# A change to a kernel

A Trainium2 kernel in raw Bass for eight cores. Each change is traced through the code before it is run; then its result is given, and at the end why.

## The inputs

From the reference program:

~~~python
D_MODEL = 2048
BATCH = 1
SEQ = 8192
DEPTH = 1
DEC_BATCH = 128
DEC_SEQ = 8
PAST_LEN = 8192
HEAD_DIM = 64
N_Q_HEADS = 16
N_KV_HEADS = 4
GROUP = N_Q_HEADS // N_KV_HEADS
ATTN_WIDTH = N_Q_HEADS * HEAD_DIM
KV_WIDTH = N_KV_HEADS * HEAD_DIM
WINDOW = 128
BLOCK = 128
CONV_CH = D_MODEL // 2
CONV_WIDTH = 31
D_FF = 256 * (-(-8 * D_MODEL // (3 * 256)))
ROPE_THETA = 10000.0
LN_EPS = 1e-5
ALPHA = (2 * DEPTH) ** 0.25
BETA = (8 * DEPTH) ** -0.25
ATTN_SCALE = HEAD_DIM ** -0.5
NEG = -1e30
N_IN = ATTN_WIDTH + 2 * KV_WIDTH + 2 * CONV_CH + 2 * D_MODEL
SPLITS = tuple(np.cumsum([ATTN_WIDTH, KV_WIDTH, KV_WIDTH, CONV_CH, CONV_CH, D_MODEL]).tolist())
def setup_inputs(seed: int = 0) -> dict:
    key = jax.random.key(seed)
    ks = jax.random.split(key, 26)
    nbuf = min(WINDOW, PAST_LEN)
    f32 = jnp.float32
    def nrm(k, shape, scale):
        return jax.random.normal(k, shape, f32) * scale
    return {
        "x_prompt": nrm(ks[0], (BATCH, SEQ, D_MODEL), 1.0),
        "x_sample": nrm(ks[1], (DEC_BATCH, DEC_SEQ, D_MODEL), 1.0),
        "c_prompt": nrm(ks[2], (BATCH, D_MODEL), 1.0),
        "c_sample": nrm(ks[3], (DEC_BATCH, D_MODEL), 1.0),
        "cache_k_win": nrm(ks[4], (DEPTH, DEC_BATCH, nbuf, N_KV_HEADS, HEAD_DIM), 1.0),
        "cache_v_win": nrm(ks[5], (DEPTH, DEC_BATCH, nbuf, N_KV_HEADS, HEAD_DIM), 1.0),
        "state_conv": nrm(ks[6], (DEPTH, DEC_BATCH, CONV_WIDTH - 1, CONV_CH), 0.5),
        "w_ada": nrm(ks[7], (DEPTH, D_MODEL, 6 * D_MODEL), 0.5 * D_MODEL ** -0.5),
        "b_ada": nrm(ks[8], (DEPTH, 6 * D_MODEL), 0.1),
        "w_in": nrm(ks[9], (DEPTH, D_MODEL, N_IN), D_MODEL ** -0.5),
        "attn_sinks": nrm(ks[10], (DEPTH, N_Q_HEADS), 0.5),
        "w_dw": nrm(ks[11], (DEPTH, CONV_WIDTH, CONV_CH), CONV_WIDTH ** -0.5),
        "b_dw": nrm(ks[12], (DEPTH, CONV_CH), 0.01),
        "cn_gain": 1.0 + nrm(ks[13], (DEPTH, CONV_CH), 0.01),
        "cn_bias": nrm(ks[14], (DEPTH, CONV_CH), 0.01),
        "w_br_attn": nrm(ks[15], (DEPTH, ATTN_WIDTH, D_MODEL), BETA * ATTN_WIDTH ** -0.5),
        "w_br_conv": nrm(ks[16], (DEPTH, CONV_CH, D_MODEL), BETA * CONV_CH ** -0.5),
        "w_out": nrm(ks[17], (DEPTH, D_MODEL, D_MODEL), BETA * D_MODEL ** -0.5),
        "ln1_gain": 1.0 + nrm(ks[18], (DEPTH, D_MODEL), 0.01),
        "ln1_bias": nrm(ks[19], (DEPTH, D_MODEL), 0.01),
        "w_ffn_gate": nrm(ks[20], (DEPTH, D_MODEL, D_FF), D_MODEL ** -0.5),
        "w_ffn_up": nrm(ks[21], (DEPTH, D_MODEL, D_FF), D_MODEL ** -0.5),
        "w_ffn_down": nrm(ks[22], (DEPTH, D_FF, D_MODEL), BETA * D_FF ** -0.5),
        "ln2_gain": 1.0 + nrm(ks[23], (DEPTH, D_MODEL), 0.01),
        "ln2_bias": nrm(ks[24], (DEPTH, D_MODEL), 0.01),
    }
~~~

## The kernel

This version passes the check below. Parts that the changes do not touch are left out, as marked.

~~~python
import numpy as np
from contextlib import ExitStack
import concourse.bass as bass
import concourse.mybir as mybir
from concourse.bass_utils import run_bass_kernel_spmd
F32 = mybir.dt.float32
BF16 = mybir.dt.bfloat16
AF = mybir.ActivationFunctionType
ALU = mybir.AluOpType
AX = mybir.AxisListType
D = 2048
NCORE = 8
# ... lines 13 to 19 left out
GCH = [(96, 512), (512, 896), (896, 1280)]
KCH = [(0, 512), (512, 896), (896, 1280)]
FT = [(0, 16), (16, 32), (32, 44)]
TILES = [8, 0, 1, 2, 3, 4, 5, 6, 7]
ALL = (0, 1, 2, 3, 4, 5, 6, 7)
ATT = [("s", n, 0) for n in range(4)] + [("p", b, i) for b in range(8) for i in range(4)]
NU = len(ATT)
def start_order():
# ... lines 28 to 37 stand in the diff
    steps = [late[2 * n:2 * n + 2] for n in range(4)]
    late = late[8:]
    mixed = []
    for k in range(24):
        mixed += [conv[2 * k], conv[2 * k + 1], late[k]]
    for n in range(32):
        steps.append(mixed[72 * n // 32:72 * (n + 1) // 32])
# ... lines 45 to 53 left out
def ffn_units(th):
    lo, hi = FT[th]
    if th > 0:
        return [(j, c) for j in range(lo, hi) for c in range(3)]
    return [(0, 0), (0, 1), "T7", (1, 0), (1, 1), "T8", (0, 2), (1, 2)] + [(j, c) for j in range(2, hi) for c in range(3)]
def ring_order():
    out = [("ada", v, b) for kind, v, b in [x for x in start_order() if x[0] == "ada"]]
    out += [("glu", i) for i in range(8)] + [("k",), ("v",)] + [("q", i) for i in range(4)]
    for step in PIECES:
        out += [p for p in step if p[0] == "ada"]
    for kind, j in gate_order():
        if kind == "gate":
# ... lines 66 to 74 left out
FIDX = {item: k for k, item in enumerate([x for th in range(3) for x in ffn_units(th) if x not in ("T7", "T8")])}
SLOT = {key: n for n, key in enumerate(ORDER)}
class Flag:
# ... lines 78 to 84 left out
    def note(self, key):
        self.at[key] = self.n
class Landed:
# ... lines 88 to 94 left out
    def note(self, key):
        self.at[key] = self.n
# ... lines 97 to 99 left out
    def wait_ge(self, flag, key):
        value = flag.at[key] if self.final else flag.at.get(key, 0)
        if value > self.seen.get(id(flag), 0):
            self.seen[id(flag)] = value
            self.e.wait_ge(flag.sem, value)
# ... lines 105 to 107 left out
    def go(self, ins, key=None):
        self.flag.up(ins, key)
    def step(self, ins, key=None):
        if self.flag.n > 0:
            ins._wait_ge(self.flag.sem, self.flag.n)
        self.flag.up(ins, key)
def emit(nc, at, bank, final):
    def din(name, shape):
        return nc.dram_tensor(name, list(shape), F32, kind="ExternalInput").ap()
    def dout(name, shape):
        return nc.dram_tensor(name, list(shape), F32, kind="ExternalOutput").ap()
    def dtmp(name, shape):
        return nc.dram_tensor(name, list(shape), F32, kind="Internal").ap()
# ... lines 121 to 157 left out
    with ExitStack() as st:
# ... lines 159 to 162 left out
        def place(name, shape, dt, off):
            return nc.alloc_sbuf_tensor_at(name, list(shape), dt, offset=off)
        pe_done, act_done, dve_done = flag("pe_done"), flag("act_done"), flag("dve_done")
# ... lines 166 to 173 left out
        gf_out = [landed(f"gf{i}_out") for i in range(2)]
# ... lines 175 to 182 left out
        UT = TAB + 3072
        QO = UT + 40960
        GLU = QO + 18432
        GS = GLU + 16896
# ... lines 187 to 191 left out
        TM = MO + 1280
        YO = UT + 126976
        RING = YO + 36864
# ... lines 195 to 204 left out
        mod1 = small("mod1", [128, 2, 16, 17])
# ... lines 206 to 211 left out
        flg = small("flg", [128, 1])
# ... lines 213 to 225 left out
        uT = place("uT", [128, 16, 1280], BF16, UT)
        qT = place("qT", [128, 8, 1152], BF16, QO)
        gluT = place("gluT", [128, 8, 1056], BF16, GLU)
        gs = place("gs", [128, 8, 608], BF16, GS)
# ... lines 230 to 239 left out
        mk = place("mk", [128, 2, 256], BF16, MO)
        msc = place("msc", [128, 128], BF16, MO + 1024)
        zt0 = [place(f"zt0{i}", [128, D], BF16, TM + 4096 * i) for i in range(2)]
        P = [place(f"P{i}", [128, 4, 256], BF16, TM + 2048 * i) for i in range(2)]
        PT = place("PT", [128, 4, 2, 128], BF16, TM + 4096)
        Ob = place("Ob", [128, 256], BF16, TM + 6144)
        sq = [place(f"sq{i}", [128, 384], F32, TM + 6656 + 1536 * i) for i in range(2)]
# ... lines 247 to 254 stand in the diff
        msn = place("msn", [128, 16, 128], BF16, YO + 32768)
        qs = place("qs", [128, 2, 16, 32], BF16, YO)
        Y = place("Y", [128, 8, 3, 384], F32, YO)
        convT = place("convT", [128, 8, 1152], BF16, GLU)
        sg = [place(f"sg{i}", [128, 2, 1152], BF16, GS + 1536 + 4608 * i) for i in range(3)]
        mergedT = place("mergedT", [128, 9, 16, 128], BF16, YO)
        LATE = GS + 1536 + 3 * 4608
# ... lines 262 to 266 left out
        XS = [place("XS0", [128, D], F32, LATE + 24576), place("XS1", [128, D], F32, QO), place("XS2", [128, D], F32, QO + 8192)]
# ... lines 268 to 273 left out
        duR = place("duR", [128, 4096], BF16, YO)
        gain2 = place("gain2", [128, D], F32, YO + 8192)
        bias2 = place("bias2", [128, D], F32, YO + 16384)
        junk = place("junk", [128, D], BF16, YO + 24576)
        ring = [place(f"ring{i}", [128, 4096], BF16, RING + 8192 * i) for i in range(NRING)]
        def pool_program(e):
            pool = Lane(e, None, final)
            def load(*key):
                n = SLOT[key]
                if n >= NRING:
                    pool.wait_ge(pe_done, ("ring", n - NRING))
                    pool.wait_ge(ring_in[n % NRING], n - NRING)
                kind = key[0]
                if kind == "ada":
                    src = wa[key[1] * 8 + key[2]]
                elif kind == "glu":
                    src = w1[key[1]]
                elif kind == "k":
                    src = w1[8]
                elif kind == "v":
                    src = w1[9]
                elif kind == "q":
                    src = w1[10 + key[1]]
                elif kind == "gate":
                    src = wgt[key[1]]
                elif kind == "brw":
                    src = wbr[key[1]]
                elif kind == "wo":
                    src = wo[key[1]]
                elif kind == "gu":
                    src = w4[key[1]]
                elif kind == "dn":
# ... lines 306 to 310 left out
            for key in ORDER:
                load(*key)
                if key == ("glu", 0):
# ... lines 314 to 316 left out
                if key == ("glu", 2):
                    cache_in.up(e.dma_start(out=kcT[:], in_=kcTd.rearrange("p (a s c) -> p a s c", a=2, s=16)))
                if key == ("glu", 4):
                    cache_in.up(e.dma_start(out=vcb[:], in_=vcd.rearrange("p (s c) -> p s c", c=256)), "all")
                if key == ("glu", 6):
                    state_in.up(e.dma_start(out=gs[:, :, 0:480], in_=stTd), "all")
                if key == ("gate", 9):
                    pool.wait_ge(act_done, ("convT", 2, 7))
                    for k in range(3):
                        wo_in[k].up(e.dma_start(out=woR[k][:], in_=wo[k]), "all")
                if key == ("brw", 7):
                    pool.wait_ge(pe_done, ("gate", 15))
                    for k in range(3, 5):
                        wo_in[k].up(e.dma_start(out=woR[k][:], in_=wo[k]), "all")
                if key == ("gu", 36):
                    pool.wait_ge(pe_done, ("down", 1))
                    dx_in.up(e.dma_start(out=dxR[:], in_=w5[16]), "all")
            pool.wait_ge(pe_done, ("gu", 43))
            du_in.up(e.dma_start(out=duR[:], in_=w5[21]), "all")
        def sp_program(e):
            sp = Lane(e, None, final)
# ... lines 338 to 343 stand in the diff
                xs_in[t % 2].up(e.dma_start(out=xs[t % 2][:], in_=xin[t]), t)
                if t == 1:
                    const_in.up(e.dma_start(out=flg[:], in_=flagd))
                    const_in.up(e.dma_start(out=wdwT[:], in_=wdwd.rearrange("p (i w) -> p i w", w=31)))
                    const_in.up(e.dma_start(out=cvT[:], in_=cvd.rearrange("p (i w) -> p i w", w=3)))
                    const_in.up(e.dma_start(out=sink[:], in_=sinkd.rearrange("p (i w) -> p i w", w=4)), "all")
            rope_in.up(e.dma_start(out=rcos[:], in_=ropec))
# ... lines 351 to 356 left out
            for i8 in range(8):
                sp.wait_ge(dve_done, ("gf", i8))
                gf_out[i8 % 2].up(e.dma_start(out=cnew[i8], in_=gf[i8 % 2][:, 226:384]), i8)
            sp.wait_ge(dve_done, "kf")
            kv_out.up(e.dma_start(out=knew, in_=kf[:]))
            sp.wait_ge(act_done, "vf")
            kv_out.up(e.dma_start(out=vnew, in_=vf[:]), "all")
            for k in range(NBSL, 16 + NBSL):
                sp.wait_ge(dve_done, ("row", k - NBSL))
                c0 = ((k - NBSL) % 8) * 256
                row_out[(k - NBSL) % 2].up(e.dma_start(out=modD[(k - NBSL) // 8, :, c0:c0 + 256], in_=rowsb[(k - NBSL) % 2][:]), k - NBSL)
                if k < 16:
                    sp.wait_ge(bsl_in[k % NBSL], k - NBSL)
                    bias_slice(k)
            for k in range(2):
                sp.wait_ge(row_out[k], 14 + k)
            sp.wait_ge(act_done, ("convT", 2, 7))
            xres_in[0].up(e.dma_start(out=XS[0][:], in_=xin[9]), 0)
            sp.wait_ge(pe_done, ("gate", 15))
# ... lines 376 to 379 left out
            sp.wait_ge(pe_done, ("br", 15))
# ... lines 381 to 383 left out
            for p in range(9):
                sp.wait_ge(dve_done, ("x1", p))
                x1_out[p % 3].up(e.dma_start(out=x1D[TILES[p]], in_=XS[p % 3][:]), p)
                if p + 3 < 9:
                    sp.wait_ge(act_done, ("z1", p))
                    sp.wait_ge(x1_out[p % 3], p)
                    xres_in[p % 3].up(e.dma_start(out=XS[p % 3][:], in_=xin[TILES[p + 3] + 1]), p + 3)
            sp.wait_ge(act_done, ("z1", 8))
            sp.wait_ge(pe_done, ("T1", 8))
            for k in range(3):
                sp.wait_ge(x1_out[k], 6 + k)
            sp.wait_ge(pe_done, ("gu", 4))
# ... lines 396 to 398 left out
            for t in range(9):
                sp.wait_ge(pe_done, ("gu", 5 + t))
                xr_in[t].up(e.dma_start(out=XR[:, t, :], in_=x1D[t]), "all")
            sp.wait_ge(pe_done, ("gu", 20))
# ... lines 403 to 405 left out
            sp.wait_ge(du_in, "all")
            lng2_in.up(e.dma_start(out=gain2[:], in_=lngb[2:3, :].broadcast_to([128, D])))
            lng2_in.up(e.dma_start(out=bias2[:], in_=lngb[3:4, :].broadcast_to([128, D])), "all")
            for t in range(9):
                sp.wait_ge(dve_done, ("y", t))
                y_out.up(e.dma_start(out=y_main[t], in_=XR[:, t, :]), "all")
            sp.wait_ge(y_out, "all")
            sp.wait_ge(copy_out, "all")
            sp.wait_ge(kv_out, "all")
            sp.wait_ge(gf_out[0], 6)
            sp.wait_ge(gf_out[1], 7)
        def pe_program(e):
            pe = Lane(e, pe_done, final)
            cursor, holder = {}, {}
            def take(u, among=ALL):
# ... lines 421 to 423 left out
                if b in holder:
                    for reader in (act_done, dve_done):
                        if ("free", holder[b]) in reader.at:
                            pe.wait_ge(reader, ("free", holder[b]))
# ... lines 428 to 434 left out
            def release(*key):
                pe_done.note(("ring", SLOT[key]))
            def group(out, pairs, u=None):
                for i, (lhsT, rhs) in enumerate(pairs):
                    ins = e.matmul(out, lhsT=lhsT, rhs=rhs, start=(i == 0), stop=(i == len(pairs) - 1))
                if u is not None:
                    pe_done.up(ins, u)
            def ada_cols(v, b, among):
                r = slot("ada", v, b)[:].rearrange("p (k c) -> p k c", c=256)
                u = ("ada", v, b)
                p = ps[take(u, among)]
                for jj in range(2):
                    for kc in range(16):
                        ins = e.matmul(p[:, jj * 32:jj * 32 + 17], lhsT=r[:, kc, jj * 128:(jj + 1) * 128], rhs=csT[:, kc, :], start=(kc == 0), stop=(kc == 15))
                pe_done.up(ins, u)
                release("ada", v, b)
            def ada_rows(v, b, among):
                r = slot("ada", v, b)[:].rearrange("p (k c) -> p k c", c=256)
                u = ("ada", v, b)
                p = ps[take(u, among)]
                group(p[0:17, 0:256], [(csT[:, kc, :], r[:, kc, :]) for kc in range(16)], u)
                release("ada", v, b)
            def turn(u, ztile):
                for half in range(2):
                    b = take((*u, half))
                    pv = ps[b][:].bitcast(BF16).rearrange("p (k c) -> p k c", c=128)
                    for k8 in range(8):
                        kc = half * 8 + k8
                        ins = e.transpose(out=pv[:, k8, :], in_=ztile[:, kc * 128:(kc + 1) * 128], identity=identb[:])
                    pe_done.up(ins, (*u, half))
# ... lines 465 to 491 stand in the diff
            for t in range(10):
                u = ("v", t)
                p = ps[take(u)]
                group(p[:, 0:256], [(uT[:, kc, t * 128:(t + 1) * 128], r[:, kc, :]) for kc in range(16)], u)
            release("v")
            for i in range(4):
                proj("q", i, CH, (0, 1))
                release("q", i)
            def scores(n):
                kind, b, i = ATT[n]
                p = [ps[take(("S", n, h), (0, 1, 2, 3))] for h in range(4)]
                if kind == "p":
# ... lines 504 to 522 left out
                pe_done.up(ins, ("S", n))
            def turn_p(n):
                u = ("PT", n)
                pv = ps[take(u, (4,))][:].bitcast(BF16).rearrange("p (h k q) -> p h k q", h=4, k=2)
                pe.wait_ge(act_done, ("exp", n))
# ... lines 528 to 530 left out
                pe_done.up(ins, u)
            def values(n):
                kind, b, i = ATT[n]
                u = ("O", n)
                p = ps[take(u, (5,))]
                pe.wait_ge(act_done, ("free", ("PT", n)))
                for h in range(4):
                    if kind == "p":
# ... lines 539 to 547 left out
                pe_done.up(ins, u)
            def turn_o(n):
                kind, b, i = ATT[n]
                u = ("OT", n)
                pv = ps[take(u, (5,))][:].bitcast(BF16)
                if kind == "p":
# ... lines 554 to 559 left out
                pe_done.up(ins, u)
            def conv(i8, c, h):
# ... lines 562 to 569 left out
                for w in range(16 * h, 31 if h else 16):
                    ins = e.matmul(p[:, 0:npc], lhsT=diag[:, w, :], rhs=gluT[:, i8, c0 + w:c0 + w + npc], start=(w == 0), stop=(w == 30),
                                   skip_group_check=True)
                    if c == 2:
                        ins = e.matmul(p[:, 256:384], lhsT=diag[:, w, :], rhs=gs[:, i8, w * 16:w * 16 + 128], start=False, stop=(w == 30),
                                       skip_group_check=True)
                pe_done.up(ins, (*u, h))
# ... lines 577 to 579 left out
            pe.wait_ge(act_done, ("v", 9))
            pe.wait_ge(dve_done, "qs")
            scores(0)
            for n in range(NU):
# ... lines 584 to 586 left out
                if n > 0:
                    pe.wait_ge(dve_done, ("free", ("O", n - 1)))
                    turn_o(n - 1)
                for kind, *a in PIECES[n]:
                    if kind == "conv":
# ... lines 592 to 597 left out
            pe.wait_ge(dve_done, ("free", ("O", NU - 1)))
            turn_o(NU - 1)
            for kind, j in gate_order():
                if kind == "gate":
                    r = slot("gate", j)[:].rearrange("p (k c) -> p k c", c=256)
                    for w in range(2):
                        for c, (lo, hi) in enumerate(CH):
                            u = ("gate", j, w, c)
                            group(ps[take(u)][:, 0:384], [(r[:, kc, w * 128:(w + 1) * 128], uT[:, kc, lo:hi]) for kc in range(16)], u)
                    release("gate", j)
                    pe_done.note(("gate", j))
                    if j == 0:
                        pe.wait_ge(dve_done, "sums")
                        for c in range(3):
                            for w, src in ((0, ysum), (1, ysq)):
                                u = ("stat", c, w)
                                p = ps[take(u)]
                                pe_done.up(e.matmul(p[:, 0:384], lhsT=onesf[:], rhs=src[:, c, :], start=True, stop=True), u)
                else:
                    r = slot("brw", j // 2)[:].rearrange("p (j k c) -> p j k c", j=2, c=128)
                    pe.wait_ge(dve_done, ("free", ("OT", NU - 1)))
                    for c in range(3):
                        for w, src in ((0, qT), (1, convT)):
                            if w == 1:
                                pe.wait_ge(act_done, ("convT", c, 7))
                            u = ("br", j, c, w)
                            group(ps[take(u)][:, 0:384], [(r[:, j % 2, w * 8 + kc, :], src[:, kc, c * 384:(c + 1) * 384]) for kc in range(8)], u)
                    release("brw", j // 2)
                    pe_done.note(("br", j))
            def turn_x1(p):
                pe.wait_ge(act_done, ("z1", p))
                turn(("T1", p), zt5[p % 2])
            for p, t in enumerate(TILES):
                for n in range(4):
# ... lines 632 to 634 left out
                    for kc in range(16):
                        k = 2 * n + kc // 8
# ... lines 637 to 641 left out
                        ins = e.matmul(pp[:], lhsT=mergedT[:, t, kc, :], rhs=r[:, (kc % 8) * 512:(kc % 8 + 1) * 512], start=(kc == 0), stop=(kc == 15))
                    pe_done.up(ins, u)
                    if n == 1 and p >= 2:
                        turn_x1(p - 2)
            for k in range(5, 8):
                release("wo", k)
            for th in range(3):
                lo, hi = FT[th]
                for item in ffn_units(th):
                    if item in ("T7", "T8"):
                        turn_x1(int(item[1]))
                        continue
                    j, c = item
                    r = slot("gu", j)[:].rearrange("p (w k c) -> p w k c", w=2, c=128)
                    for t in range(3 * c, 3 * c + 3):
                        pe.wait_ge(dve_done, ("uT2", t, 0))
                        pe.wait_ge(dve_done if t == 8 else act_done, ("uT2", t, 1))
                    for w in range(2):
                        u = ("gu", j, c, w)
                        group(ps[take(u)][:, 0:384].rearrange("p (t c) -> p t c", t=3),
                              [(r[:, w, kc, :], mergedT[:, 3 * c:3 * c + 3, kc, :]) for kc in range(16)], u)
                    release("gu", j)
                    pe_done.note(("gu", j))
                if th < 2:
                    for n in range(4):
                        ra, rb = slot("dn", th, n, 0), slot("dn", th, n, 1)
                        for t in range(9):
                            u = ("dn", th, n, t)
                            pe.wait_ge(dve_done, ("hT", hi - 1, t // 3))
                            group(ps[take(u)][:], [(hT[:, kc, t * 128:(t + 1) * 128], (ra if kc < 8 else rb)[:, (kc % 8) * 512:(kc % 8 + 1) * 512])
                                                   for kc in range(16)], u)
                        release("dn", th, n, 0)
                        release("dn", th, n, 1)
                    pe_done.note(("down", th))
                else:
                    def last(u, p, kcs, n, t):
                        for kc in kcs:
                            k = kc // 2
# ... lines 680 to 684 left out
                            c0 = (kc % 2) * 2048 + n * 512
                            ins = e.matmul(p[:], lhsT=hT[:, kc, t * 128:(t + 1) * 128], rhs=r[:, c0:c0 + 512], start=(kc == 0), stop=(kc == 11))
                        if kcs[-1] == 11:
                            pe_done.up(ins, u)
# ... lines 689 to 698 left out
        def act_program(e):
            act = Lane(e, act_done, final)
            def psum(u):
                act.wait_ge(pe_done, u)
                return ps[bank.get(u, 0)]
            act.wait_ge(const_in, "all")
            act.go(e.activation(out=csT[:].rearrange("p k c -> p (k c)"), in_=craw[:], func=AF.Silu), "silu")
            def z0(t):
                act.wait_ge(dve_done, ("aggr", t))
                act.go(e.activation(out=rstd0[:, t % 2:t % 2 + 1], in_=mv[:, 1:2], func=AF.Sqrt, bias=eps_t[:, 0:1], scale=1.0), ("root", t))
                act.wait_ge(dve_done, ("nmr", t))
# ... lines 710 to 734 stand in the diff
                if t >= 8:
                    act.go(e.activation(out=vf[:, t - 8, :], in_=p[:, 0:256], func=AF.Copy), "vf")
                act.go(e.activation(out=vb[:, t, :], in_=p[:, 0:256], func=AF.Copy), ("free", u))
                act_done.note(("v", t))
            def exps(n):
                m = n % 2
                act.wait_ge(dve_done, ("negm", n))
                for h in range(4):
                    p = ps[bank.get(("S", n, h), 0)]
                    act.go(e.activation(out=P[m][:, h, :], in_=p[:, 0:256], func=AF.Exp, bias=sx[:, m, 1, h:h + 1], scale=0.125,
                                        accum_out=sx[:, m, 3, h:h + 1]), ("free", ("S", n, h)))
                act_done.note(("exp", n))
                act.go(e.activation(out=sx[:, m, 4, :], in_=sx[:, m, 2, :], func=AF.Exp), ("esk", n))
            def conv(i8, c):
                k = 3 * i8 + c
                act.wait_ge(pe_done, ("conv", i8, c, 1))
                if k == 0:
                    act.wait_ge(gf_out[0], 6)
                    act.wait_ge(gf_out[1], 7)
                p = ps[bank.get(("conv", i8, c), 0)]
                act.go(e.activation(out=Y[:, i8, c, :], in_=p[:, 0:384], func=AF.Identity, bias=cvT[:, i8, 0:1], scale=1.0), ("free", ("conv", i8, c)))
# ... lines 756 to 760 left out
            for n in range(NU):
                u = ("PT", n)
                p = psum(u)
                act.go(e.activation(out=PT[:].rearrange("p h k q -> p (h k q)"), in_=p[:].bitcast(BF16), func=AF.Copy), ("free", u))
                for i8, c in later:
                    conv(i8, c)
                later = [(a[0], a[1]) for kind, *a in PIECES[n] if kind == "conv" and a[2] == 1]
# ... lines 768 to 771 left out
            def gate(j):
                for w in range(2):
                    for c in range(3):
# ... lines 775 to 777 left out
                        p = psum(u)
                        act.go(e.activation(out=sg[j % 3][:, w, c * 384:(c + 1) * 384], in_=p[:, 0:384], func=AF.Sigmoid), ("free", u))
            for kind, j in gate_order():
                if kind == "gate":
# ... lines 782 to 807 left out
            def turned1(p):
# ... lines 809 to 812 left out
                pv = psum(u)[:].bitcast(BF16).rearrange("p (k c) -> p k c", c=128)
                for k8 in range(8):
                    kc = 8 + k8
                    act.go(e.activation(out=mergedT[:, t, kc, :], in_=pv[:, k8, :], func=AF.Identity, bias=mod2[:, 0, kc, 0:1], scale=mod2[:, 1, kc, 0:1]), ("free", u))
                act_done.note(("uT2", t, 1))
# ... lines 818 to 824 left out
            for th in range(3):
                for item in ffn_units(th):
                    if item in ("T7", "T8"):
                        turned1(int(item[1]))
                        continue
                    u = ("gu", *item, 0)
                    k = FIDX[item]
# ... lines 832 to 836 left out
                    p = psum(u)
                    act.go(e.activation(out=(tA if k % 2 == 0 else tB)[:], in_=p[:, 0:384], func=AF.Silu), ("free", u))
# ... lines 839 to 843 left out
        def dve_program(e):
            dve = Lane(e, dve_done, final)
            def psum(u):
                dve.wait_ge(pe_done, u)
                return ps[bank.get(u, 0)]
# ... lines 849 to 851 left out
            dve.go(e.tensor_scalar(out=bT[:, 1, :], in0=bT[:, 1, :], scalar1=1.0, scalar2=None, op0=ALU.add))
            dve.go(e.tensor_scalar(out=bT[:, 3, :], in0=bT[:, 3, :], scalar1=1.0, scalar2=None, op0=ALU.add), "bT")
            dve.go(e.tensor_scalar(out=nsink[:], in0=sink[:], scalar1=-1.0, scalar2=None, op0=ALU.mult))
            def ada_cols(v, b):
                u = ("ada", v, b)
                dst, src = (mod1, v) if v < 2 else (mod2, v - 3)
                p = psum(u)
                dve.go(e.tensor_tensor(out=dst[:, src, 2 * b:2 * b + 2, :], in0=p[:, 0:64].rearrange("p (j c) -> p j c", j=2)[:, :, 0:17],
                                       in1=bT[:, 2 * (v > 1) + src, 2 * b:2 * b + 2].unsqueeze(2).to_broadcast([128, 2, 17]), op=ALU.add), ("free", u))
            def turned0(t):
                u = ("T0", t, 1)
                p = psum(u)
                dve.go(e.tensor_copy(out=uT[:, 8:16, t * 128:(t + 1) * 128], in_=p[:].bitcast(BF16).rearrange("p (k c) -> p k c", c=128)), ("free", u))
            def stat(t):
                dve.wait_ge(xs_in[t % 2], t)
                dve.fence()
                for c in range(4):
                    dve.go(e.bn_stats(out=stats[:, c, :], in_=xs[t % 2][:, c * 512:(c + 1) * 512]))
                dve.step(e.bn_aggr(out=mv[:], in_=stats[:]), ("aggr", t))
                dve.wait_ge(act_done, ("root", t))
# ... lines 872 to 911 stand in the diff
                ua, ub = (name, i, c, 0), (name, i, c, 1)
                pa = psum(ua)
                dve.step(e.tensor_tensor(out=rt[0][:, 0:n], in0=pa[:, 0:n], in1=rcos[:, lo:hi], op=ALU.mult))
                dve.go(e.tensor_tensor(out=rt[1][:, 0:n], in0=pa[:, 0:n], in1=rsin[:, lo:hi], op=ALU.mult), ("free", ua))
                pb = psum(ub)
                dve.go(e.tensor_tensor(out=rt[2][:, 0:n], in0=pb[:, 0:n], in1=rsin[:, lo:hi], op=ALU.mult))
                dve.go(e.tensor_tensor(out=rt[3][:, 0:n], in0=pb[:, 0:n], in1=rcos[:, lo:hi], op=ALU.mult), ("free", ub))
                dve.step(e.tensor_tensor(out=dst_a, in0=rt[0][:, 0:n], in1=rt[2][:, 0:n], op=ALU.subtract))
                dve.go(e.tensor_tensor(out=dst_b, in0=rt[3][:, 0:n], in1=rt[1][:, 0:n], op=ALU.add), ("rope", name, i, c))
                if fp:
                    dve.go(e.tensor_tensor(out=kf[:, 0, :], in0=rt[0][:, n - 256:n], in1=rt[2][:, n - 256:n], op=ALU.subtract))
# ... lines 923 to 928 stand in the diff
            dve.fence()
            for ab in range(2):
                dve.go(e.tensor_copy(out=qs[:, ab, :, :].rearrange("p s (i t) -> p i t s", i=4),
                                     in_=qT[:, :, 1024:1152].rearrange("p (i a) (t s) -> p a i t s", a=2, s=16)[:, ab, :, :, :]), "qs")
            def biggest(n):
                m = n % 2
                dve.wait_ge(pe_done, ("S", n))
# ... lines 936 to 939 left out
                if n >= 2:
                    dve.wait_ge(act_done, ("esk", n - 2))
                dve.step(e.scalar_tensor_tensor(out=sx[:, m, 1, :], in0=sx[:, m, 0, :], scalar=-0.125, in1=nsink[:, i, :], op0=ALU.mult, op1=ALU.min))
                dve.step(e.tensor_tensor(out=sx[:, m, 2, :], in0=sx[:, m, 1, :], in1=sink[:, i, :], op=ALU.add), ("negm", n))
            def recip(n):
                m = n % 2
                dve.wait_ge(act_done, ("esk", n))
                dve.step(e.tensor_tensor(out=sx[:, m, 3, :], in0=sx[:, m, 3, :], in1=sx[:, m, 4, :], op=ALU.add))
                dve.step(e.reciprocal(out=sx[:, m, 5, :], in_=sx[:, m, 3, :]))
            def norm(n):
                u = ("O", n)
                p = psum(u)
                dve.step(e.tensor_tensor(out=Ob[:].rearrange("p (h d) -> p h d", h=4), in0=p[:, 0:256].rearrange("p (h d) -> p h d", h=4),
                                         in1=sx[:, n % 2, 5, :].unsqueeze(2).to_broadcast([128, 4, 64]), op=ALU.mult), ("free", u))
            def turned_o(n):
                kind, b, i = ATT[n]
                u = ("OT", n)
                pv = psum(u)[:].bitcast(BF16)
                if kind == "p":
                    dve.go(e.tensor_copy(out=qT[:, 2 * i:2 * i + 2, b * 128:(b + 1) * 128], in_=pv[:, 0:256].rearrange("p (g q) -> p g q", g=2)), ("free", u))
                else:
                    dst = qT[:, :, 1024:1152].rearrange("p (i g) (t s) -> p g i t s", g=2, s=16)
                    src = pv[:, 0:512].rearrange("p (h g x i t) -> p h g x i t", h=4, g=2, x=2, i=4)
                    for h in range(4):
                        for x in range(2):
                            half = slice(64 * x, 64 * x + 64)
                            for g in range(2):
                                dve.go(e.tensor_copy(out=dst[half, g, :, :, 4 * b + h], in_=src[half, h, g, x, :, :]), ("free", u))
            def sums(i8, c):
                k = 3 * i8 + c
                dve.wait_ge(act_done, ("sq", k))
# ... lines 971 to 973 left out
                else:
                    dve.step(e.tensor_tensor(out=ysum[:, c, :], in0=ysum[:, c, :], in1=Y[:, i8, c, :], op=ALU.add))
                    dve.go(e.tensor_tensor(out=ysq[:, c, :], in0=ysq[:, c, :], in1=sq[k % 2][:], op=ALU.add), ("sum", k))
            def diagonal(i8, h):
                lo, hi = (0, 16) if h == 0 else (16, 31)
                if i8 > 0:
                    dve.wait_ge(pe_done, ("conv", i8 - 1, 2, h))
                dve.go(e.tensor_tensor(out=diag[:, lo:hi, :], in0=identb[:].unsqueeze(1).to_broadcast([128, hi - lo, 128]),
                                       in1=wdwT[:, i8, lo:hi].unsqueeze(2).to_broadcast([128, hi - lo, 128]), op=ALU.mult), ("diag", i8, h))
# ... lines 983 to 991 left out
            for n in range(NU):
# ... lines 993 to 1001 left out
                for kind, *a in PIECES[n]:
                    if kind == "ada" and a[0] in (2, 5):
                        u = ("ada", *a)
# ... lines 1005 to 1007 left out
                        p = psum(u)
                        dve.go(e.tensor_tensor(out=rowsb[rows % 2][:], in0=p[0:17, 0:256], in1=bsl[rows % NBSL][:], op=ALU.add), ("free", u))
                        dve_done.note(("row", rows))
                        rows += 1
                    elif kind == "ada":
                        ada_cols(*a)
                    elif kind == "conv":
# ... lines 1015 to 1024 left out
            dve_done.note("sums")
            turned_o(NU - 1)
            for c in range(3):
                pm = psum(("stat", c, 0))
                dve.step(e.tensor_copy(out=cm[:, c, :], in_=pm[:, 0:384]), ("free", ("stat", c, 0)))
                dve.step(e.tensor_tensor(out=cr[:, c, :], in0=cm[:, c, :], in1=cm[:, c, :], op=ALU.mult))
                pq = psum(("stat", c, 1))
                dve.step(e.tensor_tensor(out=cr[:, c, :], in0=pq[:, 0:384], in1=cr[:, c, :], op=ALU.subtract), ("free", ("stat", c, 1)))
                dve_done.note(("cvar", c))
            for c in range(3):
                dve.wait_ge(act_done, ("croot", c))
                dve.go(e.reciprocal(out=cr[:, c, :], in_=cr[:, c, :]))
                for i8 in range(8):
                    dve.step(e.tensor_tensor(out=Y[:, i8, c, :], in0=Y[:, i8, c, :], in1=cm[:, c, :], op=ALU.subtract))
                    dve.step(e.tensor_tensor(out=Y[:, i8, c, :], in0=Y[:, i8, c, :], in1=cr[:, c, :], op=ALU.mult), ("cnorm", c, i8))
            dve.wait_ge(act_done, ("convT", 2, 7))
            for j in range(16):
                for c in range(3):
                    ua, uc = ("br", j, c, 0), ("br", j, c, 1)
                    pa = psum(ua)
                    dve.wait_ge(act_done, ("free", ("gate", j, 1, c)))
                    dve.step(e.tensor_tensor(out=tA[:], in0=pa[:, 0:384], in1=sg[j % 3][:, 0, c * 384:(c + 1) * 384], op=ALU.mult), ("free", ua))
                    pc = psum(uc)
                    dve.go(e.tensor_tensor(out=tB[:], in0=pc[:, 0:384], in1=sg[j % 3][:, 1, c * 384:(c + 1) * 384], op=ALU.mult), ("free", uc))
                    dve.step(e.tensor_tensor(out=mergedT[:, 3 * c:3 * c + 3, j, :], in0=tA[:].rearrange("p (t c) -> p t c", t=3),
                                             in1=tB[:].rearrange("p (t c) -> p t c", t=3), op=ALU.add), ("merged", j, c))
            def resid(u, n, G, X, col, first, key):
                p = psum(u)
                cs = slice(n * 512, (n + 1) * 512)
                dve.step(e.tensor_tensor(out=tW[:], in0=p[:], in1=G[:, cs], op=ALU.mult), ("free", u))
# ... lines 1055 to 1068 left out
            def before1(p):
                pp = p % 2
                dve.wait_ge(act_done, ("var1", p))
# ... lines 1072 to 1075 left out
            def before2(p):
                pp = p % 2
                dve.wait_ge(act_done, ("var2", p))
                root(pp, 8)
                dve.step(e.tensor_tensor(out=ln[:, pp, 9:10], in0=ln[:, pp, 5:6], in1=ln[:, pp, 8:9], op=ALU.mult), ("nmr2", p))
            def turned1(p):
                t = TILES[p]
                for half in range(2 if t == 8 else 1):
                    u = ("T1", p, half)
                    pv = psum(u)[:].bitcast(BF16).rearrange("p (k c) -> p k c", c=128)
                    for k8 in range(8):
                        kc = half * 8 + k8
# ... lines 1088 to 1113 left out
            def mult(j, c):
                k = FIDX[(j, c)]
                u = ("gu", j, c, 1)
                dve.wait_ge(act_done, ("free", ("gu", j, c, 0)))
                p = psum(u)
                jj = j % 16
                dve.go(e.tensor_tensor(out=hT[:, jj, c * 384:(c + 1) * 384], in0=p[:, 0:384], in1=(tA if k % 2 == 0 else tB)[:], op=ALU.mult), ("free", u))
                dve_done.note(("hT*", k))
                dve_done.note(("hT", j, c))
            for th in range(3):
                lo, hi = FT[th]
# ... lines 1125 to 1129 left out
                if th < 2:
                    if th == 0:
                        dve.wait_ge(g2_in, "all")
                    for n in range(4):
                        cs = slice(n * 512, (n + 1) * 512)
# ... lines 1135 to 1139 left out
                            dve.step(e.tensor_tensor(out=tW[:], in0=p[:], in1=(g2s if t == 8 else g2p)[:, cs], op=ALU.mult), ("free", u))
# ... lines 1141 to 1145 left out
            def after(t):
                pp = t % 2
                dve.wait_ge(act_done, ("var3", t))
# ... lines 1149 to 1184 left out
def kernel(x_prompt, x_sample, c_prompt, c_sample, cache_k_win, cache_v_win, state_conv,
# ... lines 1186 to 1192 left out
    glu = [np.concatenate([1536 + np.arange(i * 128, (i + 1) * 128), 2560 + np.arange(i * 128, (i + 1) * 128)]) for i in range(8)]
# ... lines 1194 to 1267 left out
    return tuple(np.ascontiguousarray(a).astype(np.float32) for a in out)
~~~

## The check

Each version is built for the chip and then run in the instruction-level simulator with its race detector on. The run must end, and the outputs must be finite and agree with the reference within bounds. A version can fail by a data race, a semaphore race, a deadlock, NaN or inf, wrong values, a read of memory that it has not written, or a refusal by the build. The simulator fills memory that was never written with NaN and refuses most reads of bytes that still belong to an earlier tile.

## Change 1, to the kernel above

~~~diff
--- before.py
+++ after.py
@@ -28,10 +28,15 @@
     out, t = [], 0
     for k in range(16):
         out.append(("ada", k % 2, k // 2))
-        while t < 10 and (t + 1) * 16 <= (k + 1) * 10:
+        if k in (3, 5, 7, 9):
             out.append(("T", t))
             t += 1
     return out
+def glu_order():
+    out = [("glu", 0, 0), ("glu", 1, 0), ("T", 4), ("T", 5), ("T", 6), ("glu", 2, 0), ("glu", 3, 0), ("glu", 0, 1), ("glu", 1, 1),
+           ("T", 7), ("T", 8), ("T", 9), ("glu", 2, 1), ("glu", 3, 1)]
+    return out + [("glu", i, 2) for i in range(4)] + [("glu", i, c) for i in range(4, 8) for c in range(3)]
+GIDX = {(i, c): k for k, (i, c) in enumerate([x[1:] for x in glu_order() if x[0] == "glu"])}
 def pieces():
     late = [("ada", 2, b) for b in range(8)] + [("ada", v, b) for b in range(8) for v in (3, 4)] + [("ada", 5, b) for b in range(8)]
     conv = [("conv", i8, c, h) for i8 in range(8) for c in range(3) for h in range(2)]
@@ -247,8 +252,8 @@
         cm = place("cm", [128, 3, 384], F32, TM)
         cr = place("cr", [128, 3, 384], F32, TM + 4608)
         xs = [place(f"xs{i}", [128, D], F32, YO + 8192 * i) for i in range(2)]
-        sgt = [place(f"sgt{i}", [128, 416], F32, YO + 1664 * i) for i in range(2)]
-        gf = [place(f"gf{i}", [128, 384], F32, YO + 3328 + 1536 * i) for i in range(2)]
+        sgt = [place(f"sgt{i}", [128, 416], F32, QO + 1664 * i) for i in range(2)]
+        gf = [place(f"gf{i}", [128, 384], F32, QO + 3328 + 1536 * i) for i in range(2)]
         rt = [place(f"rt{i}", [128, 512], F32, YO + 6400 + 2048 * i) for i in range(4)]
         kcT = place("kcT", [128, 2, 16, 128], BF16, YO + 16384)
         vcb = place("vcb", [128, 16, 256], BF16, YO + 24576)
@@ -338,6 +343,8 @@
             const_in.up(e.dma_start(out=craw[:], in_=cT))
             const_in.up(e.dma_start(out=bT[:], in_=badaT.rearrange("p (v c) -> p v c", v=4)))
             for t in range(10):
+                if t == 4:
+                    sp.wait_ge(pe_done, ("ada", 1, 5))
                 if t >= 2:
                     sp.wait_ge(act_done, ("z", t - 2))
                     sp.wait_ge(xs_in[t % 2], t - 2)
@@ -465,27 +472,34 @@
                 pe_done.note(u)
             pe.wait_ge(ident_in, "ident")
             pe.wait_ge(act_done, "silu")
+            def turn_x(t):
+                pe.wait_ge(act_done, ("z", t))
+                turn(("T0", t), zt0[t % 2])
             for item in start_order():
                 if item[0] == "ada":
                     ada_cols(item[1], item[2], ALL)
                 else:
-                    pe.wait_ge(act_done, ("z", item[1]))
-                    turn(("T0", item[1]), zt0[item[1] % 2])
-            def proj(name, i, chunks, ws):
+                    turn_x(item[1])
+            def proj(name, i, chunks, ws, cs=(0, 1, 2)):
                 r = slot(name, i) if i is not None else slot(name)
                 rv = r[:].rearrange("p (k c) -> p k c", c=256)
-                for c, (lo, hi) in enumerate(chunks):
+                for c in cs:
+                    lo, hi = chunks[c]
                     for w in ws:
                         u = (name, i, c, w)
                         p = ps[take(u)]
                         for kc in range(16):
-                            pe.wait_ge(dve_done, ("u", kc))
+                            pe.wait_ge(dve_done, ("u", c, kc))
                             ins = e.matmul(p[:, 0:hi - lo], lhsT=rv[:, kc, w * 128:(w + 1) * 128], rhs=uT[:, kc, lo:hi],
                                            start=(kc == 0), stop=(kc == 15))
                         pe_done.up(ins, u)
-            for i8 in range(8):
-                proj("glu", i8, GCH, (1, 0))
-                release("glu", i8)
+            for kind, *a in glu_order():
+                if kind == "T":
+                    turn_x(a[0])
+                else:
+                    proj("glu", a[0], GCH, (1, 0), (a[1],))
+                    if a[1] == 2:
+                        release("glu", a[0])
             proj("k", None, KCH, (0, 1))
             release("k")
             r = slot("v")[:].rearrange("p (k c) -> p k c", c=256)
@@ -710,25 +724,37 @@
                 if t >= 2:
                     act.wait_ge(pe_done, ("T0", t - 2))
                 act.go(e.activation(out=zt0[t % 2][:], in_=xs[t % 2][:], func=AF.Identity, bias=nmr0[:, t % 2:t % 2 + 1], scale=rstd0[:, t % 2:t % 2 + 1]), ("z", t))
+            def turned0(t):
+                u = ("T0", t, 0)
+                p = psum(u)
+                act.go(e.activation(out=uT[:, 0:8, t * 128:(t + 1) * 128], in_=p[:].bitcast(BF16).rearrange("p (k c) -> p k c", c=128), func=AF.Copy), ("free", u))
             z0(0)
             for item in start_order():
                 if item[0] == "T":
                     t = item[1]
-                    if t + 1 < 10:
+                    if t < 3:
                         z0(t + 1)
-                    u = ("T0", t, 0)
-                    p = psum(u)
-                    act.go(e.activation(out=uT[:, 0:8, t * 128:(t + 1) * 128], in_=p[:].bitcast(BF16).rearrange("p (k c) -> p k c", c=128), func=AF.Copy), ("free", u))
-            act_done.note("start")
-            for i8 in range(8):
-                for c, (lo, hi) in enumerate(GCH):
-                    u = ("glu", i8, c, 1)
-                    k = 3 * i8 + c
-                    p = psum(u)
-                    if k >= 2:
-                        act.wait_ge(dve_done, ("sgt", k - 2))
-                    act.go(e.activation(out=sgt[k % 2][:, 0:hi - lo], in_=p[:, 0:hi - lo], func=AF.Sigmoid), ("free", u))
-                    act_done.note(("sgt", k))
+                    turned0(t)
+            for kind, *a in glu_order():
+                if kind == "T":
+                    t = a[0]
+                    if t not in (6, 9):
+                        z0(t + 1)
+                    turned0(t)
+                    continue
+                i8, c = a
+                lo, hi = GCH[c]
+                k = GIDX[(i8, c)]
+                if (i8, c) in ((0, 0), (0, 1)):
+                    z0(4 if c == 0 else 7)
+                u = ("glu", i8, c, 1)
+                p = psum(u)
+                if k == 0:
+                    act.wait_ge(dve_done, ("nmr", 3))
+                if k >= 2:
+                    act.wait_ge(dve_done, ("sgt", k - 2))
+                act.go(e.activation(out=sgt[k % 2][:, 0:hi - lo], in_=p[:, 0:hi - lo], func=AF.Sigmoid), ("free", u))
+                act_done.note(("sgt", k))
             for t in range(10):
                 u = ("v", t)
                 p = psum(u)
@@ -872,40 +898,65 @@
                 dve.go(e.reciprocal(out=rstd0[:, t % 2:t % 2 + 1], in_=rstd0[:, t % 2:t % 2 + 1]))
                 dve.step(e.tensor_scalar(out=nmr0[:, t % 2:t % 2 + 1], in0=mv[:, 0:1], scalar1=rstd0[:, t % 2:t % 2 + 1], scalar2=-1.0,
                                          op0=ALU.mult, op1=ALU.mult), ("nmr", t))
+            def modulate(c, kc):
+                if kc == 0:
+                    dve.wait_ge(act_done, ("free", ("T0", 3 * c + 3, 0)))
+                lo, hi = KCH[c]
+                hi = min(hi, 1152)
+                x = uT[:, kc, lo:hi]
+                dve.step(e.tensor_scalar(out=x, in0=x, scalar1=mod1[:, 1, kc, 0:1], scalar2=mod1[:, 0, kc, 0:1], op0=ALU.mult, op1=ALU.add), ("u", c, kc))
+                if c == 2:
+                    v = uT[:, kc, 1152:1280].rearrange("p (t s) -> p t s", s=16)
+                    dve.go(e.tensor_tensor(out=v, in0=v, in1=mod1[:, 1, kc, 1:17].unsqueeze(1).to_broadcast([128, 8, 16]), op=ALU.mult))
+                    dve.step(e.tensor_tensor(out=v, in0=v, in1=mod1[:, 0, kc, 1:17].unsqueeze(1).to_broadcast([128, 8, 16]), op=ALU.add), ("u", c, kc))
             stat(0)
+            ready, turned = [], 0
             for item in start_order():
                 if item[0] == "ada":
                     ada_cols(item[1], item[2])
+                    if item[1] == 1:
+                        ready += [2 * item[2], 2 * item[2] + 1]
                 else:
                     t = item[1]
-                    if t < 9:
+                    if t < 3:
                         stat(t + 1)
                     turned0(t)
-            dve.wait_ge(act_done, ("free", ("T0", 9, 0)))
-            for kc in range(16):
-                dve.step(e.tensor_scalar(out=uT[:, kc, 0:1152], in0=uT[:, kc, 0:1152], scalar1=mod1[:, 1, kc, 0:1], scalar2=mod1[:, 0, kc, 0:1],
-                                         op0=ALU.mult, op1=ALU.add))
-                v = uT[:, kc, 1152:1280].rearrange("p (t s) -> p t s", s=16)
-                dve.go(e.tensor_tensor(out=v, in0=v, in1=mod1[:, 1, kc, 1:17].unsqueeze(1).to_broadcast([128, 8, 16]), op=ALU.mult))
-                dve.step(e.tensor_tensor(out=v, in0=v, in1=mod1[:, 0, kc, 1:17].unsqueeze(1).to_broadcast([128, 8, 16]), op=ALU.add), ("u", kc))
-            for i8 in range(8):
-                for c, (lo, hi) in enumerate(GCH):
-                    u = ("glu", i8, c, 0)
-                    k = 3 * i8 + c
-                    p = psum(u)
-                    dve.wait_ge(act_done, ("sgt", k))
-                    if c < 2:
-                        dve.go(e.tensor_tensor(out=gluT[:, i8, lo - 96:hi - 96], in0=p[:, 0:hi - lo], in1=sgt[k % 2][:, 0:hi - lo], op=ALU.mult), ("free", u))
-                        dve_done.note(("sgt", k))
-                        if c == 0:
-                            dve.step(e.tensor_scalar(out=gluT[:, i8, 0:32], in0=gluT[:, i8, 0:32], scalar1=flg[:, 0:1], scalar2=None, op0=ALU.mult))
-                    else:
-                        if i8 >= 2:
-                            dve.wait_ge(gf_out[i8 % 2], i8 - 2)
-                        dve.step(e.tensor_tensor(out=gf[i8 % 2][:], in0=p[:, 0:384], in1=sgt[k % 2][:, 0:384], op=ALU.mult), ("free", u))
-                        dve_done.note(("sgt", k))
-                        dve.step(e.tensor_copy(out=gluT[:, i8, 800:1056], in_=gf[i8 % 2][:, 0:256]))
-                        dve.go(e.tensor_copy(out=gs[:, i8, 480:608], in_=gf[i8 % 2][:, 256:384]), ("gf", i8))
+                    turned = t + 1
+                if turned == 4:
+                    for kc in ready:
+                        modulate(0, kc)
+                    ready = []
+            def glu(i8, c):
+                lo, hi = GCH[c]
+                u = ("glu", i8, c, 0)
+                k = GIDX[(i8, c)]
+                p = psum(u)
+                dve.wait_ge(act_done, ("sgt", k))
+                if c < 2:
+                    dve.go(e.tensor_tensor(out=gluT[:, i8, lo - 96:hi - 96], in0=p[:, 0:hi - lo], in1=sgt[k % 2][:, 0:hi - lo], op=ALU.mult), ("free", u))
+                    dve_done.note(("sgt", k))
+                    if c == 0:
+                        dve.step(e.tensor_scalar(out=gluT[:, i8, 0:32], in0=gluT[:, i8, 0:32], scalar1=flg[:, 0:1], scalar2=None, op0=ALU.mult))
+                else:
+                    if i8 >= 2:
+                        dve.wait_ge(gf_out[i8 % 2], i8 - 2)
+                    dve.step(e.tensor_tensor(out=gf[i8 % 2][:], in0=p[:, 0:384], in1=sgt[k % 2][:, 0:384], op=ALU.mult), ("free", u))
+                    dve_done.note(("sgt", k))
+                    dve.step(e.tensor_copy(out=gluT[:, i8, 800:1056], in_=gf[i8 % 2][:, 0:256]))
+                    dve.go(e.tensor_copy(out=gs[:, i8, 480:608], in_=gf[i8 % 2][:, 256:384]), ("gf", i8))
+            for kind, *a in glu_order():
+                if kind == "T":
+                    t = a[0]
+                    if t not in (6, 9):
+                        stat(t + 1)
+                    turned0(t)
+                    if t in (6, 9):
+                        for kc in range(16):
+                            modulate(t // 3 - 1, kc)
+                else:
+                    if tuple(a) in ((0, 0), (0, 1)):
+                        stat(4 if a[1] == 0 else 7)
+                    glu(*a)
             dve.wait_ge(rope_in, "all")
             def rope(name, i, c, lo, hi, dst_a, dst_b, fp):
                 n = hi - lo
@@ -923,6 +974,8 @@
                     dve.go(e.tensor_tensor(out=kf[:, 1, :], in0=rt[3][:, n - 256:n], in1=rt[1][:, n - 256:n], op=ALU.add), "kf")
             for c, (lo, hi) in enumerate(KCH):
                 rope("k", None, c, lo, hi, kT[:, 0, lo:hi], kT[:, 1, lo:hi], c == 2)
+            dve.wait_ge(gf_out[0], 6)
+            dve.wait_ge(gf_out[1], 7)
             for i in range(4):
                 for c, (lo, hi) in enumerate(CH):
                     rope("q", i, c, lo, hi, qT[:, 2 * i, lo - 128:hi - 128], qT[:, 2 * i + 1, lo - 128:hi - 128], False)
~~~

### Trace

1. The hunks in order.
- `start_order` emits T0 to T3 after k = 3, 5, 7, 9. New `glu_order` and `GIDX` put T4 to T9 among the glu chunks.
- `sgt` and `gf` move from YO to QO.
- SP waits for ("ada", 1, 5) before loading xs 4.
- PE gets `turn_x`, `proj` gains `cs`, its wait becomes ("u", c, kc), and glu follows `glu_order`.
- ACT gets `turned0`, interleaved `z0` calls, sgt slots by `GIDX`, and loses the "start" note.
- DVE gets `modulate` per chunk and interleaved `stat` and `glu`.
- DVE waits for `gf_out` before the q ropes.

2. Order lists. `start_order` still yields 16 ada items in the same order, so the ada part of `ring_order` is unchanged. `glu_order` holds (0,0) (1,0) T4 T5 T6 (2,0) (3,0) (0,1) (1,1) T7 T8 T9 (2,1) (3,1), then (0..3, 2), then twelve more. That is 8 + 4 + 12 = 24 glu items and six T items; with T0 to T3 all ten tiles are covered. `GIDX` gives (0,0) 0, (1,0) 1, (2,0) 2, (0,1) 4, (7,2) 23.

3. Ring capacity. Are four glu weights now held together without deadlock? `release("glu", a[0])` runs only at c == 2, so glu 0 to 3 must all be resident before glu 0 is released. SLOT for glu 3 is 19, and `load` waits for ("ring", 19 - NRING). With NRING 3 that is glu 0, a cycle; with 4 it is slot 15, ("ada", 1, 7), released long before. The NRING line is left out. The last down projection contracts kc 0 to 11 in six weight tiles. `dxR` holds `w5[16]` and `duR` holds `w5[21]`, which leaves four for the ring. Each tile carries all n (`c0 = (kc % 2) * 2048 + n * 512`), so four ring slots are strongly implied. Then glu 4, slot 20, waits for glu 0 only after (0,2), and no earlier glu item needs it. The suspicion closes on that inference.

4. New place of sgt and gf. sgt spans QO to QO+3328 and gf QO+3328 to QO+6400, inside qT (18432 bytes). The move frees YO, where xs0 and xs1 (YO to YO+16384) stay live to T9. The printed first writers of qT are the q ropes. Before them DVE waits `gf_out[0], 6` and `gf_out[1], 7`, so the DMA reads of gf are finished. All ACT sgt writes were awaited by DVE through ("sgt", k), and the DVE reads precede the ropes, where the `dve.step` that first writes qT waits for the lane's full count. SP reaches its gf loop before it waits for "kf", and gf 7 comes before the q ropes, so the wait forms no cycle. Other early tenants of QO, if any, would stand in lines left out; ACT waits ("nmr", 3) before the first sgt write.

5. xs and the overlays left in YO. rt is YO+6400 to YO+14592, over both xs buffers. DVE writes rt only after `modulate(2, 0)` waited for ("free", ("T0", 9, 0)), which ACT issues after z 9 and PE's T9 turn. Thus every xs read on ACT is complete. qs at YO is later still. kcT starts at YO+16384, where xs1 ends.

6. Statistics by hand. T0 to T2 call stat and z0 for 1, 2, 3; T3 calls none. Glu (0,0) calls 4, T4 calls 5, T5 calls 6, T6 none; (0,1) calls 7, T7 calls 8, T8 calls 9, T9 none. ACT and DVE use the same conditions, so 0 to 9 each occur once. xs 6 is loaded after `("z", 4)`, and z covers the bn_stats reads through aggr and nmr. zt0 slot 0 is rewritten at z 6 after `("T0", 4)`. rstd0 and nmr0 are rewritten for t only after xs t, hence after z t-2. mv is overwritten by stat(t+1) only after ("root", t).

7. Can the four programs block each other? PE T4 needs z 4, which ACT issues before sigmoid (0,0). It needs aggr 4, which DVE issues before glu (0,0), needing only xs 4. SP's wait ("ada", 1, 5) is k = 11, reached by PE after T3 without tile 4. PE T6 needs z 6: ACT does it in its T5 item, with ("T0", 4) from PE and stat(6) in DVE's T5 item, after `turned0(4)`. For (0,1), z 7 needs xs 7, loaded after z 5. From (0,0) to T5 eight banks can be filled; T6 then needs banks that (0,0) frees, and ACT and DVE free those before asking for T6. No cycle appears.

8. Modulation. `ready` after T3 holds kc 0 to 9 (k = 9 is ada (1,4)). Then k = 11, 13, 15 add 10-11, 12-13, 14-15, each handled at once since `turned` is 4: sixteen in all. mod1 is read as a pointer scalar right after `ada_cols` wrote it by `go`. The Trainium skill, on the Vector engine, warns that such a same-engine read can be stale without a semaphore. `dve.step` waits for the lane's full count, so mod1 and the DVE half of uT have landed. The ACT half is covered by the wait on T0 3, 6 and 9. Chunks are columns 0:512, 512:896 and 896:1152; c = 2 adds 1152:1280 for the samples. Its `go` multiply precedes a `step` add.

9. PE reads of uT. GCH chunks (96,512), (512,896), (896,1280) each lie inside the KCH chunk of the same index, and so do the k chunks. The final ("u", 2, kc) value is that of the second step, which covers the sample columns. While (2,0) reads columns 96:512, DVE modulates 512:896: disjoint. The v projection follows glu waits on every chunk and kc. `rv` is fetched afresh for each of three calls; the body of `slot` is left out, but repeated calls need no new load.

10. sgt and gf counters. ACT waits for ("sgt", k-2), DVE for ("sgt", k), both using GIDX in the order executed. For k = 5, (1,1) uses slot 1 after k = 3 is consumed. c == 2 items run i8 = 0 to 7 in order, so `gf_out[i8 % 2], i8 - 2` remains right. The copies after gf are ordered by `step`.

11. Removed names. "start" on act_done and ("u", kc) are no longer recorded. No printed line waits for "start"; a left-out line that did would fail at `flag.at[key]` in the final emission. The printed code gives no such reader, so this remains a residual doubt. All replaced PE waits use the new key.

12. Weighing. No fault follows from the printed lines. The riskiest accesses are the shared QO bytes, closed by `dve.wait_ge(gf_out[1], 7)` and its partner, and the partial-uT matmuls, closed by `pe.wait_ge(dve_done, ("u", c, kc))`. The remaining doubts are NRING and a hidden "start" reader. The forecast is a pass.

Verdict before the run: it passes the check (chance of passing: 83 in 100).

### Result

The version passed the check.

## Why change 1 passed

A near version failed with a data race:

~~~text
RaceCondition: Single-core race (core 0)
WRITE(qT_73) without proper synchronization with prior op READ(gf0_102) that updates gf0_out to 64, but this WRITE only waited on gf0_out >= 48. The prior op is SDMA packets on HWDGE queue of SP (qSPDynamicHW) engines 0,1,2,3,4,5,6,7,8,9,10,11,12,13,14,15 (#29 on engine 0).
Prior Instruction I-652 :  SP DMACopy out=[dt.float32@cnew_set+121344:[[158, 128], [1, 158]]] in=[dt.float32@gf0_102_set+226:[[384, 128], [1, 158]]] queue=qSPDynamicHW mode=Copy oob_is_err=True cce_op=AluOpType.bypass single_packet=False ant_dge_precooked=True  update:S[gf0_out]+=16
[cut]
~~~

From that version to this one:

~~~diff
--- before.py
+++ after.py
@@ -975,4 +975,6 @@
             for c, (lo, hi) in enumerate(KCH):
                 rope("k", None, c, lo, hi, kT[:, 0, lo:hi], kT[:, 1, lo:hi], c == 2)
+            dve.wait_ge(gf_out[0], 6)
+            dve.wait_ge(gf_out[1], 7)
             for i in range(4):
                 for c, (lo, hi) in enumerate(CH):
~~~

The change moves `gf` from YO to QO, so `gf0` and `gf1` now occupy bytes of `qT`. SP copies each `gf` to `cnew` by DMA, and the q ropes on DVE later write `qT` over the same bytes. The easiest place to break is therefore the end of the glu part: the last two copies, for i8 = 6 and 7, can still be reading when the q ropes write.

The lines that keep it right are `dve.wait_ge(gf_out[0], 6)` and `dve.wait_ge(gf_out[1], 7)`, placed before the q loop. `gf_out[0]` gains 16 for each of i8 = 0, 2, 4, 6, so key 6 means 64.

The near version lacked exactly these two lines. Its message names a write of `qT` against the read of `gf0` that brings `gf0_out` to 64, with only 48 waited for. The 48 is what DVE already had from `dve.wait_ge(gf_out[i8 % 2], i8 - 2)` at i8 = 6, which waits for copy 4. The message names `gf0` only; that `gf1` was exposed in the same way follows from the code.

The rule comes from the message and the Trainium skill's DMA page: a DMA's bytes are free once its full completion count has arrived.

On a chip. No chip run of this version is shown, and a pass in the simulator leaves that open.

The trace in hindsight. The forecast was right. Step 4 decided it: it names the `gf` bytes inside `qT` and the two waits before the q ropes.

Step 7 is right that PE reaches ("ada", 1, 5) after T3: T3 follows k = 9 and that item is k = 11. Recounted, the other numbers hold: 24 glu items, six T items, `gf` to QO+6400, rt to YO+14592.

Step 3 rested on an inferred NRING, step 9 on the body of `slot`, step 4 on other QO tenants left out, step 11 on a hidden "start" reader; the pass settles these for the simulator.

To carry over. When a buffer that a DMA still reads is moved onto bytes another tensor will take, check that the new tensor's first writer waits for the last DMA's full count on every buffer, not for the count left by the double-buffer wait.
